# A change to a kernel

A Trainium2 kernel in Tile for eight cores. Each change is traced through the code before it is run; then its result is given, and at the end why.

## The inputs

From the reference program:

~~~python
D_MODEL = 1024
BATCH = 1
SEQ = 1024
DEPTH = 2
HEAD_DIM = 128
HEADS_PER_GROUP = 4
ATT_PATTERNS = ((128, 1), (512, 4), (2048, 16))
N_GROUPS = 3
N_ATT_HEADS = N_GROUPS * HEADS_PER_GROUP
ATT_QKV_WIDTH = N_ATT_HEADS * HEAD_DIM
ATT_OUT_WIDTH = HEADS_PER_GROUP * HEAD_DIM
ATT_BLOCK = 64
NEG_INF = -1e30
LRU_WIDTH = D_MODEL
LRU_BLOCKS = 4
LRU_BLOCK_WIDTH = LRU_WIDTH // LRU_BLOCKS
CONV_WIDTH = 4
CONV_LEFT = 2
RG_C = 8.0
NORM_EPS = 1e-6
IN_WIDTH = 3 * ATT_QKV_WIDTH + ATT_OUT_WIDTH + 2 * LRU_WIDTH + 2 * D_MODEL
kernel_name = "hybrid_dilated_attn_rglru_encoder"
_drawn_inputs = setup_float32
def setup_float32(seed: int = 0) -> dict:
    key = jax.random.key(0)
    ks = jax.random.split(key, 16)
    f32 = jnp.float32
    nrm = lambda k, shp, scale: jax.random.normal(k, shp, f32) * scale
    a_init = jax.random.uniform(ks[11], (DEPTH, 2, LRU_WIDTH), f32, 0.9, 0.999)
    p0 = a_init ** (1.0 / RG_C)
    return {
        "x": nrm(ks[0], (BATCH, SEQ, D_MODEL), 1.0),
        "norm_g": 1.0 + nrm(ks[1], (DEPTH, D_MODEL), 0.1),
        "w_in": nrm(ks[2], (DEPTH, D_MODEL, IN_WIDTH), D_MODEL ** -0.5),
        "b_gate": nrm(ks[3], (DEPTH, 2 * D_MODEL), 0.1),
        "conv_w": nrm(ks[4], (DEPTH, CONV_WIDTH, LRU_WIDTH), CONV_WIDTH ** -0.5),
        "conv_b": nrm(ks[5], (DEPTH, LRU_WIDTH), 0.05),
        "rg_w_a": nrm(ks[6], (DEPTH, 2, LRU_BLOCKS, LRU_BLOCK_WIDTH, LRU_BLOCK_WIDTH), LRU_BLOCK_WIDTH ** -0.5),
        "rg_b_a": nrm(ks[7], (DEPTH, 2, LRU_WIDTH), 0.1),
        "rg_w_x": nrm(ks[8], (DEPTH, 2, LRU_BLOCKS, LRU_BLOCK_WIDTH, LRU_BLOCK_WIDTH), LRU_BLOCK_WIDTH ** -0.5),
        "rg_b_x": nrm(ks[9], (DEPTH, 2, LRU_WIDTH), 0.1),
        "rg_lam": jnp.log(p0) - jnp.log1p(-p0),
        "w_o_att": nrm(ks[12], (DEPTH, ATT_OUT_WIDTH, D_MODEL), ATT_OUT_WIDTH ** -0.5),
        "w_o_lru": nrm(ks[13], (DEPTH, LRU_WIDTH, D_MODEL), LRU_WIDTH ** -0.5),
        "w_out": nrm(ks[14], (DEPTH, D_MODEL, D_MODEL), D_MODEL ** -0.5),
        "final_g": 1.0 + nrm(ks[15], (D_MODEL,), 0.1),
    }
def setup_float32(seed=0):
    import zlib
    import numpy as np
    out = dict(_drawn_inputs(seed))
    spreads = {}
    factors = {'rg_b_a': 5.793, 'rg_b_x': 3.164}
    for name, (base, spread) in spreads.items():
        noise = np.random.default_rng([zlib.crc32(name.encode()), seed]).standard_normal(out[name].shape)
        drawn = base * np.exp(spread * noise) if base else spread * noise
        out[name] = __import__('jax').numpy.asarray(drawn.astype(out[name].dtype))
    for name, factor in factors.items():
        out[name] = (out[name] * factor).astype(out[name].dtype)
    return out
def setup_inputs():
    return {k: jnp.asarray(v).astype(jnp.bfloat16) for k, v in setup_float32(0).items()}
~~~

## The kernel

This version passes the check below. Parts that the changes do not touch are left out, as marked.

~~~python
import numpy as np
import ml_dtypes
import concourse.bass as bass
from concourse import mybir
from concourse.libnrt import PhysicalAddress, get_dma_mask_from_physical, logical_to_physical_core_id
AF = mybir.ActivationFunctionType
ALU = mybir.AluOpType
BF = mybir.dt.bfloat16
F32 = mybir.dt.float32
GROUPS = [list(range(8))]
S = 1024
D = 1024
MASKED = 1e30
PIECES = ((0,), (1,), (2, 3), (4, 5), (6, 7))
WHERE = {k: (i, j) for i, ks in enumerate(PIECES) for j, k in enumerate(ks)}
CQ, CK, CV, CGA, CXL, CGL, CGT = 0, 1536, 3072, 4608, 5120, 6144, 7168
def input_shard_spec():
    return {"x": (None, ("core_a", "core_b", "hbm"), None)}
def _dist_tables():
    out = np.full((2, 128, 2048), MASKED, np.float32)
    i = np.arange(128)[:, None]
    for p in range(2):
        t = out[p]
        band = lambda d, u: np.where(np.abs(d) <= 64, u * np.abs(d), MASKED)
        for r in range(2):
            j = np.arange(256)[None, :]
            jq = 2 * i + r
            t[:, 512 * r : 512 * r + 256] = band(2 * (j - jq), 1)
            t[:, 512 * r + 256 : 512 * r + 512] = band(2 * (j - jq) + 1 - 2 * p, 1)
            for s in range(2):
                jh = (256 if s == 0 else -32) + np.arange(32)[None, :]
                o = 1024 + 64 * (2 * s + r)
                t[:, o : o + 32] = band(2 * (jh - jq), 1)
                t[:, o + 32 : o + 64] = band(2 * (jh - jq) + 1 - 2 * p, 1)
        for s in range(2):
            ik = (128 if s == 0 else -64) + np.arange(64)[None, :]
            t[:, 1280 + 64 * s : 1344 + 64 * s] = band(ik - i, 4)
            d2 = np.abs(np.arange(256)[None, :] - 128 * s - i)
            t[:, 1536 + 256 * s : 1792 + 256 * s] = np.where(d2 % 4 == 0, 4 * d2, MASKED)
        t[:, 1408:1536] = band(np.arange(128)[None, :] - i, 4)
    return out.astype(ml_dtypes.bfloat16)
def _slope_table():
    out = np.zeros((8, 128, 4), np.float32)
    for c in range(8):
        for g in range(3):
            out[c, :, g] = -(2.0 ** (-8.0 * (g * 4 + c // 2 + 1) / 12.0))
    return out
def kernel(tc, ins, outs):
    nc = tc.nc
    with (
        tc.sbuf_pool(name="const", bufs=1) as cp,
        tc.sbuf_pool(name="wts", bufs=1) as wp,
        tc.sbuf_pool(name="act", bufs=1) as ap,
        tc.psum_pool(name="ps", bufs=1) as pp,
    ):
        _body(tc, nc, ins, outs, cp, wp, ap, pp)
def _body(tc, nc, ins, outs, cp, wp, ap, pp):
    V, A, G, T, SP = nc.vector, nc.scalar, nc.gpsimd, nc.tensor, nc.sync
# ... lines 59 to 62 left out
    def edge(later, earlier, sync=False):
        kind = mybir.DependencyClass.Sync if sync else mybir.DependencyClass.NoSync
        tc.add_manual_dep(later.ins, earlier.ins.name, mybir.DependencyInfo(kind, mybir.DependencyReason.DATA), reason="order")
    def order(*seq):
        for a, b in zip(seq, seq[1:]):
            edge(b, a)
    def pj(shape=(128, 512), dt=F32):
        return pp.tile(list(shape), dt, name="pj", tag="pj", bufs=4)
    xT = cp.tile([128, 8, 128], BF, name="xT")
    x1 = cp.tile([128, 8, 128], BF, name="x1")
    xb = ap.tile([128, 1024], BF, name="xb", tag="P", bufs=2)
    A.dma_start(out=xb[:], in_=ins["x"][0, :, :])
    ident = cp.tile([128, 128], BF, name="ident")
    A.dma_start(out=ident[:], in_=ident_d[:, :])
    prow = cp.tile([128, 128], BF, name="prow")
# ... lines 78 to 93 left out
    def load(**kw):
        ld = SP.dma_start(**kw)
        if late[0] is not None:
            edge(ld, late[0], sync=True)
        if depth[0] and len(chain) >= depth[0]:
            edge(ld, chain[-depth[0]], sync=True)
        chain.append(ld)
    r0 = 0
    rows = {}
    def load_rows(key, src, n, eng=None):
        nonlocal r0
        if eng is None:
            load(out=prow[r0 : r0 + n, :], in_=src)
        else:
            eng.dma_start(out=prow[r0 : r0 + n, :], in_=src)
        rows[key] = r0
        r0 += n
    load_rows("ng", ins["norm_g"][:, :].rearrange("l (k p) -> (l k) p", p=128), 16, A)
    prm = cp.tile([128, 128], F32, name="prm")
    W = [dict(), dict()]
    def ldw(l, key, col, bufs=2):
        t = wp.tile([128, 8, 128], BF, name="w_" + key, tag="w_" + key, bufs=1)
        load(out=t[:], in_=w_in[l, :, col].rearrange("(k p) f -> p k f", p=128))
        W[l][key] = t
    def load_first(l):
        ldw(l, "xo", bass.ds(own + CXL, 128))
        ldw(l, "gl", bass.ds(own + CGL, 128))
        if l == 0:
            load_rows("cwo", ins["conv_w"][:, :, bass.ds(own, 128)].rearrange("l j c -> (l j) c"), 8)
            load_rows("cbo", ins["conv_b"][:, bass.ds(own, 128)], 2)
            load_rows("ba", ins["rg_b_a"][:, :, bass.ds(own, 128)].rearrange("l j c -> (l j) c"), 4)
            load_rows("bx", ins["rg_b_x"][:, :, bass.ds(own, 128)].rearrange("l j c -> (l j) c"), 4)
            load_rows("lam", ins["rg_lam"][:, :, bass.ds(own, 128)].rearrange("l j c -> (l j) c"), 4)
            load_rows("bgo", ins["b_gate"][:, bass.ds(own, 128)], 2)
            load_rows("bgl", ins["b_gate"][:, bass.ds(own + 1024, 128)], 2)
    def load_local(l):
        ldw(l, "k0", bass.ds(hoff + CK, 128))
        ldw(l, "v0", bass.ds(hoff + CV, 128))
    def load_mid(l):
        ldw(l, "q0", bass.ds(hoff + CQ, 128))
        ldw(l, "ga", bass.ds(hoff + CGA, 128))
        lw = wp.tile([128, 2, 2, 2, 128], BF, name="w_lru", tag="w_lru", bufs=1)
        for m, key in enumerate(("rg_w_a", "rg_w_x")):
            for hf, ro in enumerate((ownc, othc)):
                load(
                    out=lw[:, m, :, hf, :],
                    in_=ins[key][l, :, :, :, bass.ds(ownc, 128)]
                    .rearrange("d n p c -> (n p) d c")[bass.ds(blk + ro, 128), :, :],
                )
        W[l]["lru"] = lw
    def load_more(l):
        ldw(l, "k1", bass.ds(hoff + (CK + 512), 128))
        ldw(l, "q1", bass.ds(hoff + (CQ + 512), 128))
        ldw(l, "k2", bass.ds(hoff + (CK + 1024), 128))
    def load_rest(l):
        ldw(l, "q2", bass.ds(hoff + (CQ + 1024), 128))
        t = wp.tile([128, 8, 256], BF, name="w_v12", tag="w_v12", bufs=1)
        for g in range(2):
            load(
                out=t[:, :, g * 128 : g * 128 + 128],
                in_=w_in[l, :, bass.ds(hoff + (CV + 512 + 512 * g), 128)].rearrange("(k p) f -> p k f", p=128),
            )
        W[l]["v12"] = t
        ldw(l, "gt0", bass.ds(own + CGT, 128))
        ldw(l, "gt1", bass.ds(own + (CGT + 1024), 128))
    def load_big(l):
        for key, nm, n in (("ol", "w_o_lru", 8), ("oa", "w_o_att", 4), ("out", "w_out", 8)):
            t = wp.tile([128, n, 1024], BF, name="w_" + key, tag="w_" + key, bufs=1)
            for c in range(n // 2):
                load(out=t[:, 2 * c : 2 * c + 2, :],
                     in_=ins[nm][l, c * 256 : c * 256 + 256, :].rearrange("(k p) f -> p k f", p=128))
            W[l][key] = t
    load_first(0)
    bias = cp.tile([128, 4, 1024], F32, name="bias")
    dist = ap.tile([128, 2048], BF, name="dist", tag="z", bufs=2)
    slope = cp.tile([128, 4], F32, name="slope")
    def tables(s_, act):
        done = []
        def put(s_, r_, c0, n, o, g):
            dst, src = bias[:, 2 * s_ + r_, c0 : c0 + n], dist[:, o : o + n]
            if act:
                done.append(A.activation(out=dst, in_=src, func=AF.Copy, scale=slope[:, g : g + 1]))
            else:
                done.append(G.tensor_scalar(out=dst, in0=src, scalar1=slope[:, g : g + 1], scalar2=1.0, op0=ALU.mult, op1=ALU.mult))
        for r_ in range(2):
            put(s_, r_, 0, 512, 512 * r_, 0)
            put(s_, r_, 512, 64, 1024 + 64 * (2 * s_ + r_), 0)
            put(s_, r_, 576, 64, 1280 + 64 * s_, 1)
            put(s_, r_, 640, 128, 1408, 1)
            put(s_, r_, 768, 256, 1536 + 256 * s_, 2)
        return done
    hident = cp.tile([128, 128], BF, name="hident")
    halve = V.tensor_scalar(out=hident[:], in0=ident[:], scalar1=0.5, scalar2=None, op0=ALU.mult)
    dident = cp.tile([128, 128], BF, name="dident")
    psel = cp.tile([128, 32], F32, name="psel")
    pick = [V.tensor_tensor(out=psel[:], in0=ident[:, 0:32], in1=ident[:, 32:64], op=ALU.add)]
    for c in (2, 3):
        pick.append(V.tensor_tensor(out=psel[:], in0=psel[:], in1=ident[:, 32 * c : 32 * c + 32], op=ALU.add))
    double = V.tensor_scalar(out=dident[:], in0=ident[:], scalar1=2.0, scalar2=None, op0=ALU.mult)
    cst = cp.tile([128, 4], F32, name="cst")
# ... lines 194 to 197 left out
    ones = cp.tile([128, 128], BF, name="ones")
    V.memset(ones[:], 1.0)
    idle = ap.tile([128, 512], BF, name="idle", tag="xl", bufs=1)
    V.memset(idle[:], 0.0)
    warm = pp.tile([128, 512], F32, name="warm", tag="sc", bufs=2)
    for _ in range(5):
        T.matmul(warm[:], lhsT=idle[:, 0:128], rhs=idle[:], start=True, stop=True)
    ng = cp.tile([128, 16], F32, name="ng")
    pst = pj((128, 128), BF)
    T.transpose(pst[:, 0:16], prow[0:16, :], ident[0:16, 0:16])
    V.tensor_copy(out=ng[:], in_=pst[:, 0:16])
    A.preload_act_table_set("natural_log_exp_and_others")
    snts = []
    def send_piece(l, pc, src):
        ks = PIECES[pc]
        n = len(ks)
        xo = ap.tile([128, n, 128], BF, name="xo%d" % pc, tag="xo%d" % pc, bufs=1)
        snt = V.tensor_tensor(out=xo[:], in0=src,
                        in1=ng[:, 8 * l + ks[0] : 8 * l + ks[0] + n].unsqueeze(2).to_broadcast([128, n, 128]), op=ALU.mult)
        snts.append(snt)
        if l == 0 and pc == 0:
            for pid_ in pids:
                edge(snt, pid_)
        return xo
    def rstd_row(sq, behind=None):
        ps = pp.tile([128, 128], F32, name="rs", tag="sc", bufs=2)
        for k in range(8):
            mm = T.matmul(ps[:], lhsT=ones[:], rhs=sq[:, k, :], start=(k == 0), stop=(k == 7))
            if k == 0 and behind is not None:
                edge(mm, behind)
        rsb = ap.tile([128, 128], F32, name="rsb", tag="rsb", bufs=1)
        A.activation(out=rsb[:], in_=ps[:], func=AF.Ln, bias=cst[:, 2:3])
        A.activation(out=rsb[:], in_=rsb[:], func=AF.Exp, scale=-0.5)
        return rsb
    def gather(snd, sq, first):
        NP = len(PIECES)
        ev = [ap.tile([128, 8, len(ks), 128], BF, name="ev%d" % pc, tag="ev%d" % pc, bufs=1) for pc, ks in enumerate(PIECES)]
        evr = ap.tile([128, 8, 128], F32, name="evr", tag="gs", bufs=1)
        with tc.collective(replica_groups=GROUPS, shared_outs=[e[:] for e in ev] + [evr[:]], sems=NP + 1) as cc:
            def piece(pc):
                return cc.remote_dma_broadcast_einops(ev[pc][:], snd[pc][:], remote_sem=cc.sems[pc], repeat="R p k t -> S p R k t")
# ... lines 239 to 247 left out
        return ev, evr, trig
    def pair_send(src, dst):
        with tc.collective(replica_groups=GROUPS, shared_outs=[dst[:]], sems=1, alternate_barrier_sems=True) as cc:
            n = 0
            for arm in tc.SwitchCoreId([mybir.EngineType.Pool], n=128):
                peer = arm.logical ^ 1
                pa = PhysicalAddress.from_phys(logical_to_physical_core_id(peer, arm.node_id_4, trn_type="TRN2"))
                mask = get_dma_mask_from_physical(arm.pa.phys, pa.phys)
                n = bin(mask).count("1")
                cc.remote_dma(dst[:], src[:], remote_sem=cc.sems[0], pid=pa.pnc, routing_id=pa.rid, dma_engine_mask=mask)
            cc.wait_inc(cc.sems[0], n, acquire=[dst[:]])
    def a2a(src, dst, pat="R p S f -> S p R f"):
        with tc.collective(replica_groups=GROUPS, shared_outs=[dst[:]], sems=1) as cc:
            inc = cc.remote_dma_broadcast_einops(dst[:], src[:], remote_sem=cc.sems[0], rearrange=pat)
            cc.wait_inc(cc.sems[0], inc, acquire=[dst[:]])
            return cc.last_trigger
    def params(behind):
        pst = pp.tile([128, 128], BF, name="pst", tag="sc", bufs=2)
        edge(T.transpose(pst[:], prow[:], ident[:]), behind)
        first = V.tensor_copy(out=prm[:], in_=pst[:])
        hb = cp.tile([128, 128], F32, name="hb")
        rest = [V.tensor_scalar(out=hb[:], in0=prm[:], scalar1=0.5, scalar2=None, op0=ALU.mult)]
        lam = rows["lam"]
        sp4 = cp.tile([128, 8], F32, name="sp4")
        A.activation(out=sp4[:, 0:4], in_=prm[:, lam : lam + 4], func=AF.Abs)
        A.activation(out=sp4[:, 0:4], in_=sp4[:, 0:4], func=AF.Exp, scale=-1.0)
        A.activation(out=sp4[:, 0:4], in_=sp4[:, 0:4], func=AF.Ln, bias=1.0)
        rest.append(V.tensor_scalar(out=sp4[:, 4:8], in0=prm[:, lam : lam + 4], scalar1=-1.0, scalar2=0.0, op0=ALU.mult, op1=ALU.max))
        rest.append(V.tensor_add(out=sp4[:, 0:4], in0=sp4[:, 0:4], in1=sp4[:, 4:8]))
        rest.append(V.tensor_scalar(out=sp4[:, 0:4], in0=sp4[:, 0:4], scalar1=-4.0, scalar2=None, op0=ALU.mult))
        return hb, sp4, first, rest
    fg = cp.tile([128, 256], BF, name="fg")
    hb = sp4 = None
    pids = []
    for eng, par in ((V, vpar), (G, gpar)):
        scr = cp.tile([128, 2], F32, name="scr%d" % len(pids))
# ... lines 284 to 286 left out
    sq0 = ap.tile([128, 8, 128], BF, name="sq0", tag="junk", bufs=1)
    for pc, ks in enumerate(PIECES):
        n = len(ks)
        pt = pj((128, n, 128), BF)
# ... lines 291 to 299 left out
        A.activation(out=sq0[:, ks[0] : ks[0] + n, :], in_=pt[:], func=AF.Square, scale=1.0 / 32.0)
        A.copy(out=xT[:, ks[0] : ks[0] + n, :], in_=pt[:])
    for _ in range(4):
        wm = T.matmul(warm[:], lhsT=idle[:, 0:128], rhs=idle[:], start=True, stop=True)
        edge(wm, tp)
    for l in range(2):
        w = W[l]
        ps4 = [pj() for _ in range(4)]
        def piece_in(ev, steps):
            for pc, key in steps:
                for nh in range(2):
                    for k in PIECES[pc]:
                        mm = T.matmul(ps4[nh if key == "xo" else 2 + nh][:], lhsT=w[key][:, k, :],
                                      rhs=ev[pc][:, 4 * nh : 4 * nh + 4, WHERE[k][1], :], start=(k == 0), stop=(k == 7))
            return mm
# ... lines 315 to 327 left out
        def full_k(wt, nh, k, ps):
            return T.matmul(ps[:], lhsT=wt[:, k, :], rhs=ev[WHERE[k][0]][:, 4 * nh : 4 * nh + 4, WHERE[k][1], :], start=(k == 0), stop=(k == 7))
        def full(wt, nh, ps):
            for k in range(8):
                full_k(wt, nh, k, ps)
# ... lines 333 to 339 left out
        mm = piece_in(ev, ((0, "gl"), (1, "xo"), (1, "gl"), (2, "xo"), (3, "xo"), (2, "gl")))
# ... lines 341 to 343 left out
        xp = [ap.tile([128, len(ks), 512], BF, name="xp%d" % pc, tag="xp%d" % pc, bufs=1) for pc, ks in enumerate(PIECES)]
# ... lines 345 to 354 left out
        gr = ap.tile([128, 1024], BF, name="gr", tag="h0", bufs=1)
        for nh in range(2):
            rawg.append(A.copy(out=gr[:, 512 * nh : 512 * nh + 512], in_=ps4[2 + nh][:]))
            grs = G.tensor_tensor(out=gr[:, 512 * nh : 512 * nh + 512], in0=gr[:, 512 * nh : 512 * nh + 512], in1=rsf[:, 512 * nh : 512 * nh + 512], op=ALU.mult)
        def half(wt, ps, behind=None):
            for k in range(8):
                mm = T.matmul(ps[:], lhsT=wt[:, k, :], rhs=xp[WHERE[k][0]][:, WHERE[k][1], :], start=(k == 0), stop=(k == 7))
                if k == 0 and behind is not None:
                    edge(mm, behind)
            return mm
        xl = ap.tile([128, 1028], BF, name="xl", tag="xl", bufs=1)
# ... lines 366 to 370 left out
        xc = ap.tile([128, 1024], BF, name="xc", tag="xc", bufs=1)
        xco = ap.tile([128, 1024], BF, name="xco", tag="xco", bufs=1)
        cw = rows["cwo"] + 4 * l
        cb = rows["cbo"] + l
        acc = ap.tile([128, 1024], F32, name="cacc", tag="cacc", bufs=1)
# ... lines 376 to 386 left out
        sg = ap.tile([128, 1024], BF, name="sg", tag="sg", bufs=1)
        for nh in range(2):
            th = ap.tile([128, 512], BF, name="th", tag="th", bufs=2)
# ... lines 390 to 392 left out
        qT = ap.tile([128, 3, 2, 256], BF, name="qT", tag="qT", bufs=1)
        kv = ap.tile([128, 1024], BF, name="kv", tag="kv", bufs=1)
        kvo = ap.tile([128, 1024], BF, name="kvo", tag="kvo", bufs=1)
        kp = ap.tile([128, 2, 2, 256], BF, name="kp", tag="kp", bufs=1)
        v12 = ap.tile([128, 2, 2, 256], BF, name="v12", tag="v12", bufs=1)
        vc = ap.tile([128, 2, 2, 128], BF, name="vc", tag="vc", bufs=1)
        ps = pj()
        half(w["k0"], ps)
        rawk = A.copy(out=kv[:, 0:512], in_=ps[:])
        ps = pj((128, 4, 128))
# ... lines 403 to 407 left out
        if l == 0:
            order(rawk, *tables(0, True))
# ... lines 410 to 418 left out
        if l == 0:
            order(scale, *tables(1, False))
        q0mm = []
        def qproj(g):
            ps = pj()
            mm = half(w["q%d" % g], ps, v0mm)
            if g == 0:
                q0mm.append(mm)
            if g == 2:
                return A.activation(out=qT[:, g].rearrange("d r i -> d i r"), in_=ps[:].rearrange("d (i r) -> d i r", r=2),
                                    func=AF.Copy, scale=128.0 ** -0.5)
            return V.tensor_scalar(out=qT[:, g].rearrange("d r i -> d i r"), in0=ps[:].rearrange("d (i r) -> d i r", r=2),
                            scalar1=128.0 ** -0.5, scalar2=None, op0=ALU.mult)
        def kproj(g):
            ps = pj()
            half(w["k%d" % g], ps)
            return V.tensor_copy(out=kp[:, g - 1].rearrange("d r i -> d i r"), in_=ps[:].rearrange("d (i r) -> d i r", r=2))
        evq0 = qproj(0)
        tanhs = []
        sa = ap.tile([128, 2, 256], BF, name="sa", tag="sa", bufs=1)
        ps = pj()
        half(w["ga"], ps, q0mm[0])
        th = ap.tile([128, 512], BF, name="th", tag="th", bufs=2)
        tanhs.append(A.activation(out=th[:], in_=ps[:], func=AF.Tanh, scale=0.5))
        for scale in scales:
            edge(scale, tanhs[0])
        asilu = V.scalar_tensor_tensor(out=sa[:].rearrange("d r i -> d i r"), in0=th[:].rearrange("d (i r) -> d i r", r=2), scalar=1.0,
                               in1=ps[:].rearrange("d (i r) -> d i r", r=2), op0=ALU.add, op1=ALU.mult)
        hs = []
        tr = {}
        for m in range(2):
            for d in range(2):
                t = ap.tile([128, 1024], BF if m else F32, name="t%d%d" % (m, d), tag="t%d%d" % (m, d), bufs=1)
# ... lines 452 to 467 left out
        evv = []
        for r in range(2):
            ps = pj((128, 2, 256))
            for c in range(2):
                for k in range(8):
                    vmm = T.matmul(ps[:, c, :], lhsT=xp[WHERE[k][0]][:, WHERE[k][1], 256 * c + r : 256 * c + r + 255 : 2], rhs=w["v12"][:, k, :],
                             start=(k == 0), stop=(k == 7))
            evv.append(A.copy(out=v12[:, r], in_=ps[:]))
# ... lines 476 to 484 left out
        for d in range(2):
            a, ix = tr[0, d], tr[1, d]
            sq = ap.tile([128, 1024], F32, name="sq", tag=("cacc", "z")[d], bufs=1 + d)
            sqs.append(V.scalar_tensor_tensor(out=sq[:], in0=a[:], scalar=1.0 - 2.0 ** -24, in1=a[:], op0=ALU.min, op1=ALU.mult))
            logs.append(A.activation(out=sq[:], in_=sq[:], func=AF.Ln, scale=-1.0, bias=1.0))
            mu = ap.tile([128, 1024], BF, name="mu", tag="mu", bufs=2)
# ... lines 491 to 494 left out
            h = ap.tile([128, 1024], BF, name="h%d" % d, tag="h%d" % d, bufs=1)
# ... lines 496 to 499 left out
        yl = ap.tile([128, 8, 128], BF, name="yl", tag="yl", bufs=1)
        gated = V.tensor_tensor(out=yl[:].rearrange("p a b -> p (a b)"), in0=hs[0][:], in1=sg[:], op=ALU.mult)
# ... lines 502 to 507 left out
        rl = ap.tile([128, 8, 128], BF, name="rl", tag="rl", bufs=1)
        a2a(yl, rl)
        for s in range(2):
            hr, hc = (0, 2) if s == 0 else (96, 1)
            for r in range(2):
                vc1 = V.tensor_copy(out=vc[0:32, s, r, :], in_=kv[hr : hr + 32, 512 + 128 * hc : 640 + 128 * hc])
                G.tensor_copy(out=vc[32:64, s, r, :], in_=kvo[hr : hr + 32, 512 + 128 * hc : 640 + 128 * hc])
                edge(vc1, gated)
                h1 = 0 if s == 0 else 64
                vc2 = V.tensor_copy(out=vc[64:128, s, r, :], in_=v12[h1 : h1 + 64, r, 1 - s, 0:128])
                edge(vc2, gated)
        ya = ap.tile([128, 8, 64], BF, name="ya", tag="ya", bufs=1)
        def scores(s, r):
            q = lambda g: qT[:, g, r, 128 * s : 128 * s + 128]
            sc = pp.tile([128, 1024], F32, name="sc", tag="sc", bufs=2)
            lo = 256 if s == 0 else 224
            l1 = 128 if s == 0 else 64
            for o, src in enumerate((kv, kvo)):
                smm = T.matmul(sc[:, 256 * o : 256 * o + 256], lhsT=q(0), rhs=src[:, 256 * s : 256 * s + 256], start=True, stop=True)
                edge(smm, vmm)
                T.matmul(sc[:, 512 + 32 * o : 544 + 32 * o], lhsT=q(0), rhs=src[:, lo : lo + 32], start=True, stop=True)
            T.matmul(sc[:, 576:640], lhsT=q(1), rhs=kp[:, 0, r, l1 : l1 + 64], start=True, stop=True)
            T.matmul(sc[:, 640:768], lhsT=q(1), rhs=kp[:, 0, r, 128 * s : 128 * s + 128], start=True, stop=True)
            T.matmul(sc[:, 768:1024], lhsT=q(2), rhs=kp[:, 1, r, :], start=True, stop=True)
            z = ap.tile([128, 1024], F32, name="z", tag=("z", "z", "t00", "t01")[2 * s + r], bufs=(2, 2, 1, 1)[2 * s + r])
            st = ap.tile([128, 4], F32, name="st", tag="st", bufs=4)
            ttr = V.tensor_tensor_reduce(out=z[:], in0=sc[:], in1=bias[:, 2 * s + r, :], scale=-1.0, scalar=3e38,
                                   op0=ALU.add, op1=ALU.min, accum_out=st[:, 0:1])
            edge(ttr, gated)
            P = ap.tile([128, 1024], BF, name="P", tag=("P", "mu")[s], bufs=2)
            A.activation(out=P[:], in_=z[:], func=AF.Exp, scale=-1.0, bias=st[:, 0:1], accum_out=st[:, 1:2])
            V.reciprocal(out=st[:, 2:3], in_=st[:, 1:2])
            dg = ap.tile([128, 128], BF, name="dg", tag="dg", bufs=4)
            V.tensor_scalar(out=dg[:], in0=hident[:], scalar1=st[:, 2:3], scalar2=None, op0=ALU.mult)
            return P, dg
        def mix(s, r, P, dg):
            PT = ap.tile([128, 8, 128], BF, name="PT", tag="PT", bufs=2)
            for hh in range(2):
                pt = pj((128, 4, 128))
                for c in range(4):
                    cc_ = 4 * hh + c
                    T.matmul(pt[:, c, :], lhsT=P[:, cc_ * 128 : cc_ * 128 + 128], rhs=dg[:], start=True, stop=True)
                if hh == 0:
                    last = A.copy(out=PT[:, 0:4, :], in_=pt[:])
                else:
                    V.tensor_copy(out=PT[:, 4:8, :], in_=pt[:])
            return PT, last
        def mixv(s, r, PT):
            chunks = [src[:, 512 + 256 * s + 128 * c : 640 + 256 * s + 128 * c] for src in (kv, kvo) for c in range(2)] + [
                vc[:, s, r, :], v12[:, r, s, 0:128], v12[:, r, 0, 128:256], v12[:, r, 1, 128:256]]
            po = pj((128, 128))
            for c in range(8):
                T.matmul(po[:], lhsT=chunks[c], rhs=PT[:, c, :], start=(c == 0), stop=(c == 7))
            V.tensor_tensor(out=ya[:, 4 * s : 4 * s + 4, r::2],
                            in0=po[:].rearrange("d (a b) -> d a b", a=4),
                            in1=sa[:, r, 128 * s : 128 * s + 128].rearrange("d (a b) -> d a b", a=4), op=ALU.mult)
        gsm = ap.tile([128, 8, 2, 128], BF, name="gs", tag="gs", bufs=1)
        tg = ap.tile([128, 8, 2, 128], BF, name="tg", tag="tg", bufs=1)
        def gate(m, nh):
            brow = rows["bgo" if m == 0 else "bgl"] + l
            ps = pj()
            full(w["gt%d" % m], nh, ps)
            act = A.activation(out=gsm[:, 4 * nh : 4 * nh + 4, m, :], in_=ps[:].rearrange("p (r t) -> p r t", r=4), func=AF.Tanh,
                               scale=0.5, bias=hb[:, brow : brow + 1])
            for lg in logs:
                edge(act, lg)
            return act
        ml = ap.tile([128, 8, 128], F32, name="ml", tag="cacc", bufs=1)
        lps = {}
        def lru_out(*fs):
            for ff in fs:
                f4, f = ff // 4, ff % 4
                if f == 0:
                    lps[f4] = pj((128, 4, 128))
                for c in range(8):
                    T.matmul(lps[f4][:, f, :], lhsT=w["ol"][:, c, ff * 128 : ff * 128 + 128], rhs=rl[:, c, :], start=(c == 0), stop=(c == 7))
                if f == 3:
                    V.scalar_tensor_tensor(out=ml[:, 4 * f4 : 4 * f4 + 4, :], in0=tg[:, 4 * f4 : 4 * f4 + 4, 1, :], scalar=1.0,
                                           in1=lps[f4][:], op0=ALU.add, op1=ALU.mult)
        t0 = scores(0, 0)
        t1 = scores(0, 1)
        gate(1, 0)
        gate(1, 1)
        t2 = scores(1, 0)
        gate(0, 0)
        p0 = mix(0, 0, *t0)
        t3 = scores(1, 1)
        p1 = mix(0, 1, *t1)
        last = gate(0, 1)
        edge(A.preload_act_table_set("natural_log_exp_and_others"), last)
        ra = ap.tile([128, 8, 64], BF, name="ra", tag="ra", bufs=1)
        with tc.collective(replica_groups=GROUPS, shared_outs=[tg[:], ra[:]], sems=2) as cc:
            inc = cc.remote_dma_broadcast_einops(tg[:], gsm[:], remote_sem=cc.sems[0], rearrange="R p S m f -> S p R m f")
            cc.wait_inc(cc.sems[0], inc, acquire=[tg[:]])
            mixv(0, 0, p0[0])
            mixv(0, 1, p1[0])
            p2 = mix(1, 0, *t2)
            lru_out(0)
            p3 = mix(1, 1, *t3)
            lru_out(1)
            mixv(1, 0, p2[0])
            mixv(1, 1, p3[0])
# ... lines 610 to 613 left out
        if l == 1:
            for h in range(4):
                fin = ap.tile([128, 7, 256], BF, name="fin%d" % h, tag=("z", "ev2", "ev3", "ev4")[h], bufs=(2, 1, 1, 1)[h])
                fill = G.memset(fin[:], 0.0) if h % 2 else A.copy(out=fin[:].rearrange("p r f -> p (r f)"), in_=bias[:].rearrange("p a f -> p (a f)")[:, 0:1792])
# ... lines 618 to 624 left out
        mg = ap.tile([128, 8, 128], BF, name="mg", tag="k0", bufs=1)
        for f2 in range(4):
            ps = pj((128, 2, 128)) if f2 == 2 else pp.tile([128, 2, 128], F32, name="oa", tag="sc", bufs=2)
# ... lines 628 to 632 left out
            ma = ap.tile([128, 2, 128], F32, name="ma", tag="ma", bufs=3)
            V.scalar_tensor_tensor(out=ma[:], in0=tg[:, fa : fa + 2, 0, :], scalar=1.0, in1=ps[:], op0=ALU.add, op1=ALU.mult)
            (V if f2 > 1 else G).tensor_tensor(out=mg[:, fa : fa + 2, :], in0=ma[:], in1=ml[:, fa : fa + 2, :], op=ALU.add)
        if l == 0:
            pf = [pj((128, len(ks), 128)) for ks in PIECES[:4]] + [pp.tile([128, 2, 128], F32, name="pf", tag="sc", bufs=2)]
            snd = []
            sq0 = ap.tile([128, 8, 128], BF, name="sq0", tag="junk", bufs=1)
# ... lines 640 to 645 left out
            for pc, ks in enumerate(PIECES):
                n, kk = len(ks), slice(ks[0], ks[0] + len(ks))
                xw = ap.tile([128, n, 128], F32, name="xw", tag="ma", bufs=3)
# ... lines 649 to 654 left out
        else:
            pso = [pj((128, 256)) for _ in range(4)]
            psq = pp.tile([128, 4], F32, name="psq", tag="sc", bufs=2)
            ssq = ap.tile([128, 4], F32, name="ssq", tag="ssq")
            junk = ap.tile([128, 4, 256], BF, name="junk", tag="junk", bufs=1)
            rs = ap.tile([128, 4], F32, name="rso", tag="rso")
            yo = ap.tile([128, 4, 256], BF, name="yo", tag="kv", bufs=1)
            yg = ap.tile([128, 4, 256], F32, name="yg", tag="cacc", bufs=1)
            def norm(q):
                for c in range(4):
                    T.matmul(psq[32 * c : 32 * c + 32, q : q + 1], lhsT=psel[:], rhs=ssq[:, q : q + 1], start=True, stop=True)
                A.activation(out=rs[:, q : q + 1], in_=psq[:, q : q + 1], func=AF.Ln, bias=cst[:, 2:3])
                A.activation(out=rs[:, q : q + 1], in_=rs[:, q : q + 1], func=AF.Exp, scale=-0.5, bias=cst[:, 3:4])
                V.tensor_scalar(out=yo[:, q, :], in0=yg[:, q, :], scalar1=rs[:, q : q + 1], scalar2=None, op0=ALU.mult)
# ... lines 669 to 711 left out
~~~

## The check

Each version is built for the chip and then run in the instruction-level simulator with its race detector on. The run must end, and the outputs must be finite and agree with the reference within bounds. A version can fail by a data race, a semaphore race, a deadlock, NaN or inf, wrong values, a read of memory that it has not written, or a refusal by the build. The simulator fills memory that was never written with NaN and refuses most reads of bytes that still belong to an earlier tile. Tile gives a tile its slot at its first write; tiles of one tag take their slots in the order in which the code first writes them, while other ready work may be reordered; a deadlock over slots is found when the kernel is built. The race detector takes semaphore waits and drains, with what follows from them, as order. Queue order serves between TensorE's matmuls and transposes, except in the row-tile case below; on another engine it does not order a compute instruction's write after an earlier compute instruction's read, whatever the distance. It also counts as data races, when nothing orders them, two engines on one PSUM bank and 32-partition quadrant, reads included; two matmuls from different row tiles of one tiling mode into one bank and quadrant; and two Pool instructions in which different Q7 cores both read or both write the same 16 partitions, the cores being counted from each operand's start partition. A wait on an engine's compute instruction covers its earlier compute instructions. Most reads of SBUF or PSUM bytes last written under another tensor's name are refused, padding included.

## Change 1, to the kernel above

~~~diff
--- before.py
+++ after.py
@@ -13,31 +13,31 @@
 MASKED = 1e30
 PIECES = ((0,), (1,), (2, 3), (4, 5), (6, 7))
 WHERE = {k: (i, j) for i, ks in enumerate(PIECES) for j, k in enumerate(ks)}
+HALO = (128, 96, 224, 192)
 CQ, CK, CV, CGA, CXL, CGL, CGT = 0, 1536, 3072, 4608, 5120, 6144, 7168
 def input_shard_spec():
     return {"x": (None, ("core_a", "core_b", "hbm"), None)}
 def _dist_tables():
-    out = np.full((2, 128, 2048), MASKED, np.float32)
-    i = np.arange(128)[:, None]
+    out = np.full((2, 128, 1664), MASKED, np.float32)
+    m = np.arange(128)[:, None]
+    n = m % 32
+    jo = 4 * n + m // 32
+    c = np.arange(128)[None, :]
+    band = lambda d, u: np.where(np.abs(d) <= 64, u * np.abs(d), MASKED)
     for p in range(2):
-        t = out[p]
-        band = lambda d, u: np.where(np.abs(d) <= 64, u * np.abs(d), MASKED)
-        for r in range(2):
-            j = np.arange(256)[None, :]
-            jq = 2 * i + r
-            t[:, 512 * r : 512 * r + 256] = band(2 * (j - jq), 1)
-            t[:, 512 * r + 256 : 512 * r + 512] = band(2 * (j - jq) + 1 - 2 * p, 1)
-            for s in range(2):
-                jh = (256 if s == 0 else -32) + np.arange(32)[None, :]
-                o = 1024 + 64 * (2 * s + r)
-                t[:, o : o + 32] = band(2 * (jh - jq), 1)
-                t[:, o + 32 : o + 64] = band(2 * (jh - jq) + 1 - 2 * p, 1)
-        for s in range(2):
-            ik = (128 if s == 0 else -64) + np.arange(64)[None, :]
-            t[:, 1280 + 64 * s : 1344 + 64 * s] = band(ik - i, 4)
-            d2 = np.abs(np.arange(256)[None, :] - 128 * s - i)
-            t[:, 1536 + 256 * s : 1792 + 256 * s] = np.where(d2 % 4 == 0, 4 * d2, MASKED)
-        t[:, 1408:1536] = band(np.arange(128)[None, :] - i, 4)
+        o = out[p]
+        o[:, 0:128] = band(2 * (c - jo), 1)
+        o[:, 128:256] = band(2 * (c - jo) + 1 - 2 * p, 1)
+        for t in range(4):
+            jq = 128 * t + jo
+            h = HALO[t] + np.concatenate([np.arange(32), 160 + np.arange(32)])[None, :]
+            o[:, 256 + 128 * t : 320 + 128 * t] = band(2 * (h - jq), 1)
+            o[:, 320 + 128 * t : 384 + 128 * t] = band(2 * (h - jq) + 1 - 2 * p, 1)
+            dn = np.abs(c - 32 * t - n)
+            o[:, 1024 + 128 * t : 1152 + 128 * t] = np.where(dn % 2 == 0, 8 * dn, MASKED)
+        for t in range(2):
+            o[:, 768 + 128 * t : 896 + 128 * t] = band(c - 64 * t - jo // 2, 4)
+            o[:, 1536 + 64 * t : 1600 + 64 * t] = band((128, 64)[t] + c[:, 0:64] - 64 * (t + 1) - jo // 2, 4)
     return out.astype(ml_dtypes.bfloat16)
 def _slope_table():
     out = np.zeros((8, 128, 4), np.float32)
@@ -164,23 +164,24 @@
                      in_=ins[nm][l, c * 256 : c * 256 + 256, :].rearrange("(k p) f -> p k f", p=128))
             W[l][key] = t
     load_first(0)
-    bias = cp.tile([128, 4, 1024], F32, name="bias")
-    dist = ap.tile([128, 2048], BF, name="dist", tag="z", bufs=2)
+    bias = cp.tile([128, 4, 704], F32, name="bias")
+    dist = ap.tile([128, 1664], BF, name="dist", tag="z", bufs=2)
     slope = cp.tile([128, 4], F32, name="slope")
-    def tables(s_, act):
+    def tables(ts, act):
         done = []
-        def put(s_, r_, c0, n, o, g):
-            dst, src = bias[:, 2 * s_ + r_, c0 : c0 + n], dist[:, o : o + n]
+        def put(t, c0, n, o, g):
+            dst, src = bias[:, t, c0 : c0 + n], dist[:, o : o + n]
             if act:
                 done.append(A.activation(out=dst, in_=src, func=AF.Copy, scale=slope[:, g : g + 1]))
             else:
                 done.append(G.tensor_scalar(out=dst, in0=src, scalar1=slope[:, g : g + 1], scalar2=1.0, op0=ALU.mult, op1=ALU.mult))
-        for r_ in range(2):
-            put(s_, r_, 0, 512, 512 * r_, 0)
-            put(s_, r_, 512, 64, 1024 + 64 * (2 * s_ + r_), 0)
-            put(s_, r_, 576, 64, 1280 + 64 * s_, 1)
-            put(s_, r_, 640, 128, 1408, 1)
-            put(s_, r_, 768, 256, 1536 + 256 * s_, 2)
+        for t in ts:
+            put(t, 0, 256, 0, 0)
+            put(t, 256, 128, 256 + 128 * t, 0)
+            put(t, 384, 128, 768 + 128 * (t % 2), 1)
+            put(t, 512, 128, 1024 + 128 * t, 2)
+            if t in (1, 2):
+                put(t, 640, 64, 1472 + 64 * t, 1)
         return done
     hident = cp.tile([128, 128], BF, name="hident")
     halve = V.tensor_scalar(out=hident[:], in0=ident[:], scalar1=0.5, scalar2=None, op0=ALU.mult)
@@ -197,6 +198,10 @@
     V.memset(cst[:, 3:4], float(np.log(0.5)))
     ones = cp.tile([128, 128], BF, name="ones")
     V.memset(ones[:], 1.0)
+    vc = cp.tile([128, 4, 128], BF, name="vc")
+    G.memset(vc[:], 0.0)
+    vh = cp.tile([128, 2, 2, 128], BF, name="vh")
+    G.memset(vh[:], 0.0)
     idle = ap.tile([128, 512], BF, name="idle", tag="xl", bufs=1)
     V.memset(idle[:], 0.0)
     warm = pp.tile([128, 512], F32, name="warm", tag="sc", bufs=2)
@@ -390,12 +395,13 @@
             A.activation(out=th[:], in_=gr[:, 512 * nh : 512 * nh + 512], func=AF.Tanh, scale=0.5)
             silu = V.scalar_tensor_tensor(out=sg[:, 512 * nh : 512 * nh + 512], in0=th[:], scalar=1.0, in1=gr[:, 512 * nh : 512 * nh + 512], op0=ALU.add, op1=ALU.mult)
             order(conv, silu)
-        qT = ap.tile([128, 3, 2, 256], BF, name="qT", tag="qT", bufs=1)
+        qT = ap.tile([128, 3, 4, 4, 32], BF, name="qT", tag="qT", bufs=1)
         kv = ap.tile([128, 1024], BF, name="kv", tag="kv", bufs=1)
         kvo = ap.tile([128, 1024], BF, name="kvo", tag="kvo", bufs=1)
-        kp = ap.tile([128, 2, 2, 256], BF, name="kp", tag="kp", bufs=1)
-        v12 = ap.tile([128, 2, 2, 256], BF, name="v12", tag="v12", bufs=1)
-        vc = ap.tile([128, 2, 2, 128], BF, name="vc", tag="vc", bufs=1)
+        kp1 = ap.tile([128, 2, 256], BF, name="kp1", tag="kp1", bufs=1)
+        kp2 = ap.tile([128, 4, 128], BF, name="kp2", tag="kp2", bufs=1)
+        v1 = ap.tile([128, 2, 2, 128], BF, name="v1", tag="v1", bufs=1)
+        v2 = ap.tile([128, 4, 128], BF, name="v2", tag="v2", bufs=1)
         ps = pj()
         half(w["k0"], ps)
         rawk = A.copy(out=kv[:, 0:512], in_=ps[:])
@@ -406,7 +412,7 @@
         evv0 = A.copy(out=kv[:, 512:1024].rearrange("p (c d) -> p c d", c=4), in_=ps[:])
         pair_send(kv, kvo)
         if l == 0:
-            order(rawk, *tables(0, True))
+            order(rawk, *tables((0, 1), True))
         scales = []
         for pc, ks in enumerate(PIECES):
             for j in range(len(ks)):
@@ -417,33 +423,34 @@
                 if pc > 2:
                     scales.append(scale)
         if l == 0:
-            order(scale, *tables(1, False))
+            order(scale, *tables((2, 3), False))
         q0mm = []
+        perm = lambda a: a.rearrange("d (n u) -> d u n", u=4)
         def qproj(g):
             ps = pj()
             mm = half(w["q%d" % g], ps, v0mm)
             if g == 0:
                 q0mm.append(mm)
             if g == 2:
-                return A.activation(out=qT[:, g].rearrange("d r i -> d i r"), in_=ps[:].rearrange("d (i r) -> d i r", r=2),
-                                    func=AF.Copy, scale=128.0 ** -0.5)
-            return V.tensor_scalar(out=qT[:, g].rearrange("d r i -> d i r"), in0=ps[:].rearrange("d (i r) -> d i r", r=2),
+                return A.activation(out=qT[:, g], in_=ps[:].rearrange("d (t n u) -> d t u n", t=4, u=4), func=AF.Copy, scale=128.0 ** -0.5)
+            return V.tensor_scalar(out=qT[:, g], in0=ps[:].rearrange("d (t n u) -> d t u n", t=4, u=4),
                             scalar1=128.0 ** -0.5, scalar2=None, op0=ALU.mult)
         def kproj(g):
             ps = pj()
             half(w["k%d" % g], ps)
-            return V.tensor_copy(out=kp[:, g - 1].rearrange("d r i -> d i r"), in_=ps[:].rearrange("d (i r) -> d i r", r=2))
+            if g == 2:
+                return V.tensor_copy(out=kp2[:], in_=perm(ps[:]))
+            return V.tensor_copy(out=kp1[:].rearrange("d r i -> d i r"), in_=ps[:].rearrange("d (i r) -> d i r", r=2))
         evq0 = qproj(0)
         tanhs = []
-        sa = ap.tile([128, 2, 256], BF, name="sa", tag="sa", bufs=1)
+        sa = ap.tile([128, 512], BF, name="sa", tag="sa", bufs=1)
         ps = pj()
         half(w["ga"], ps, q0mm[0])
         th = ap.tile([128, 512], BF, name="th", tag="th", bufs=2)
         tanhs.append(A.activation(out=th[:], in_=ps[:], func=AF.Tanh, scale=0.5))
         for scale in scales:
             edge(scale, tanhs[0])
-        asilu = V.scalar_tensor_tensor(out=sa[:].rearrange("d r i -> d i r"), in0=th[:].rearrange("d (i r) -> d i r", r=2), scalar=1.0,
-                               in1=ps[:].rearrange("d (i r) -> d i r", r=2), op0=ALU.add, op1=ALU.mult)
+        asilu = V.scalar_tensor_tensor(out=sa[:], in0=th[:], scalar=1.0, in1=ps[:], op0=ALU.add, op1=ALU.mult)
         hs = []
         tr = {}
         for m in range(2):
@@ -466,13 +473,14 @@
         evk2 = kproj(2)
         evq2 = qproj(2)
         evv = []
-        for r in range(2):
-            ps = pj((128, 2, 256))
-            for c in range(2):
+        for g in range(2):
+            ps = pj((128, 4, 128))
+            for c in range(4):
+                first_, step = ((256 * (c % 2) + c // 2, 2) if g == 0 else (c, 4))
                 for k in range(8):
-                    vmm = T.matmul(ps[:, c, :], lhsT=xp[WHERE[k][0]][:, WHERE[k][1], 256 * c + r : 256 * c + r + 255 : 2], rhs=w["v12"][:, k, :],
-                             start=(k == 0), stop=(k == 7))
-            evv.append(A.copy(out=v12[:, r], in_=ps[:]))
+                    vmm = T.matmul(ps[:, c, :], lhsT=xp[WHERE[k][0]][:, WHERE[k][1], first_ : first_ + 127 * step + 1 : step],
+                                   rhs=w["v12"][:, k, 128 * g : 128 * g + 128], start=(k == 0), stop=(k == 7))
+            evv.append(A.copy(out=(v2[:] if g else v1[:].rearrange("p r c d -> p (r c) d")), in_=ps[:]))
         pre = A.preload_act_table_set("natural_log_exp_and_others")
         for t_ in tanhs:
             edge(pre, t_)
@@ -507,60 +515,77 @@
         order(pre, exs[0], exs[1], logs[0], mus[0], logs[1], mus[1], evq2, evv[0], evv[1])
         rl = ap.tile([128, 8, 128], BF, name="rl", tag="rl", bufs=1)
         a2a(yl, rl)
-        for s in range(2):
-            hr, hc = (0, 2) if s == 0 else (96, 1)
+        for base, src, eng in ((0, kv, V), (64, kvo, G)):
+            srcv = src[:, 512:1024].rearrange("p (c d) -> p c d", c=4)
+            for dst, o in ((vc[base : base + 32, 1:3, :], srcv[96:128, 0:2, :]), (vc[base + 32 : base + 64, 1:3, :], srcv[0:32, 2:4, :]),
+                           (vc[base : base + 32, 0, :], srcv[0:32, 1, :]), (vc[base + 32 : base + 64, 3, :], srcv[96:128, 2, :])):
+                cp_ = eng.tensor_copy(out=dst, in_=o)
+                if eng is V:
+                    edge(cp_, gated)
+        edge(V.tensor_copy(out=vh[64:128, 0], in_=v1[0:64, :, 1, :]), gated)
+        edge(V.tensor_copy(out=vh[64:128, 1], in_=v1[64:128, :, 0, :]), gated)
+        ya = ap.tile([128, 8, 64], BF, name="ya", tag="ya", bufs=1)
+        def scores(*ts):
+            scs = [pp.tile([128, 1024], F32, name="sc", tag="sc", bufs=2) for _ in ts]
+            for t, sc in zip(ts, scs):
+                q0 = qT[:, 0, t].rearrange("d u n -> d (u n)")
+                for o, src in enumerate((kv, kvo)):
+                    smm = T.matmul(sc[:, 128 * o : 128 * o + 128], lhsT=q0, rhs=src[:, 128 * t : 128 * t + 128], start=True, stop=True)
+                    edge(smm, vmm)
+                    smm = T.matmul(sc[:, 256 + 64 * o : 320 + 64 * o], lhsT=q0,
+                             rhs=src[:, HALO[t] : HALO[t] + 320].rearrange("d (a b) -> d a b", a=2)[:, :, 0:32], start=True, stop=True)
+            for t, sc in zip(ts, scs):
+                def tiled(c0, n, g, keys):
+                    for u in range(4):
+                        mm = T.matmul(sc[32 * u : 32 * u + 32, c0 : c0 + n], lhsT=qT[:, g, t, u, :], rhs=keys(u), start=True, stop=True)
+                        edge(mm, smm)
+                tiled(384, 128, 1, lambda u: kp1[:, u % 2, 128 * (t // 2) : 128 * (t // 2) + 128])
+                tiled(512, 128, 2, lambda u: kp2[:, u, :])
+                if t in (1, 2):
+                    tiled(640, 64, 1, lambda u: kp1[:, u % 2, 192 - 64 * t : 256 - 64 * t])
+            out = []
+            for t, sc in zip(ts, scs):
+                n = 704 if t in (1, 2) else 640
+                z = ap.tile([128, 704], F32, name="z", tag=("z", "z", "t00", "t01")[t], bufs=(2, 2, 1, 1)[t])
+                st = ap.tile([128, 4], F32, name="st", tag="st", bufs=4)
+                ttr = V.tensor_tensor_reduce(out=z[:, 0:n], in0=sc[:, 0:n], in1=bias[:, t, 0:n], scale=-1.0, scalar=3e38,
+                                             op0=ALU.add, op1=ALU.min, accum_out=st[:, 0:1])
+                edge(ttr, gated)
+                P = ap.tile([128, 704], BF, name="P", tag=("P", "P", "mu", "mu")[t], bufs=2)
+                A.activation(out=P[:, 0:n], in_=z[:, 0:n], func=AF.Exp, scale=-1.0, bias=st[:, 0:1], accum_out=st[:, 1:2])
+                V.reciprocal(out=st[:, 2:3], in_=st[:, 1:2])
+                dg = ap.tile([128, 128], BF, name="dg", tag="dg", bufs=4)
+                V.tensor_scalar(out=dg[:], in0=hident[:], scalar1=st[:, 2:3], scalar2=None, op0=ALU.mult)
+                out.append((t, P, dg))
+            return out
+        def mix(t, P, dg):
+            PT = ap.tile([128, 6, 128], BF, name="PT", tag="PT", bufs=2)
+            for cs in ((0, 1, 2), (3, 4, 5)):
+                if t in (0, 3):
+                    cs = [c for c in cs if c < 5]
+                pt = pj((128, len(cs), 128))
+                for i, c in enumerate(cs):
+                    c0 = min(128 * c, 576)
+                    T.matmul(pt[:, i, :], lhsT=P[:, c0 : c0 + 128], rhs=dg[:], start=True, stop=True)
+                if cs[0] == 0:
+                    A.copy(out=PT[:, 0:3, :], in_=pt[:])
+                else:
+                    V.tensor_copy(out=PT[:, 3 : 3 + len(cs), :], in_=pt[:])
+            return t, PT
+        def mixv(t, PT):
+            po = pj((128, 128))
+            T.matmul(po[:], lhsT=kv[:, 512 + 128 * t : 640 + 128 * t], rhs=PT[:, 0, :], start=True, stop=False)
+            T.matmul(po[:], lhsT=kvo[:, 512 + 128 * t : 640 + 128 * t], rhs=PT[:, 1, :], start=False, stop=False)
+            cls = lambda a: a.rearrange("d (b r n) -> d r b n", b=2, r=2)
             for r in range(2):
-                vc1 = V.tensor_copy(out=vc[0:32, s, r, :], in_=kv[hr : hr + 32, 512 + 128 * hc : 640 + 128 * hc])
-                G.tensor_copy(out=vc[32:64, s, r, :], in_=kvo[hr : hr + 32, 512 + 128 * hc : 640 + 128 * hc])
-                edge(vc1, gated)
-                h1 = 0 if s == 0 else 64
-                vc2 = V.tensor_copy(out=vc[64:128, s, r, :], in_=v12[h1 : h1 + 64, r, 1 - s, 0:128])
-                edge(vc2, gated)
-        ya = ap.tile([128, 8, 64], BF, name="ya", tag="ya", bufs=1)
-        def scores(s, r):
-            q = lambda g: qT[:, g, r, 128 * s : 128 * s + 128]
-            sc = pp.tile([128, 1024], F32, name="sc", tag="sc", bufs=2)
-            lo = 256 if s == 0 else 224
-            l1 = 128 if s == 0 else 64
-            for o, src in enumerate((kv, kvo)):
-                smm = T.matmul(sc[:, 256 * o : 256 * o + 256], lhsT=q(0), rhs=src[:, 256 * s : 256 * s + 256], start=True, stop=True)
-                edge(smm, vmm)
-                T.matmul(sc[:, 512 + 32 * o : 544 + 32 * o], lhsT=q(0), rhs=src[:, lo : lo + 32], start=True, stop=True)
-            T.matmul(sc[:, 576:640], lhsT=q(1), rhs=kp[:, 0, r, l1 : l1 + 64], start=True, stop=True)
-            T.matmul(sc[:, 640:768], lhsT=q(1), rhs=kp[:, 0, r, 128 * s : 128 * s + 128], start=True, stop=True)
-            T.matmul(sc[:, 768:1024], lhsT=q(2), rhs=kp[:, 1, r, :], start=True, stop=True)
-            z = ap.tile([128, 1024], F32, name="z", tag=("z", "z", "t00", "t01")[2 * s + r], bufs=(2, 2, 1, 1)[2 * s + r])
-            st = ap.tile([128, 4], F32, name="st", tag="st", bufs=4)
-            ttr = V.tensor_tensor_reduce(out=z[:], in0=sc[:], in1=bias[:, 2 * s + r, :], scale=-1.0, scalar=3e38,
-                                   op0=ALU.add, op1=ALU.min, accum_out=st[:, 0:1])
-            edge(ttr, gated)
-            P = ap.tile([128, 1024], BF, name="P", tag=("P", "mu")[s], bufs=2)
-            A.activation(out=P[:], in_=z[:], func=AF.Exp, scale=-1.0, bias=st[:, 0:1], accum_out=st[:, 1:2])
-            V.reciprocal(out=st[:, 2:3], in_=st[:, 1:2])
-            dg = ap.tile([128, 128], BF, name="dg", tag="dg", bufs=4)
-            V.tensor_scalar(out=dg[:], in0=hident[:], scalar1=st[:, 2:3], scalar2=None, op0=ALU.mult)
-            return P, dg
-        def mix(s, r, P, dg):
-            PT = ap.tile([128, 8, 128], BF, name="PT", tag="PT", bufs=2)
-            for hh in range(2):
-                pt = pj((128, 4, 128))
-                for c in range(4):
-                    cc_ = 4 * hh + c
-                    T.matmul(pt[:, c, :], lhsT=P[:, cc_ * 128 : cc_ * 128 + 128], rhs=dg[:], start=True, stop=True)
-                if hh == 0:
-                    last = A.copy(out=PT[:, 0:4, :], in_=pt[:])
-                else:
-                    V.tensor_copy(out=PT[:, 4:8, :], in_=pt[:])
-            return PT, last
-        def mixv(s, r, PT):
-            chunks = [src[:, 512 + 256 * s + 128 * c : 640 + 256 * s + 128 * c] for src in (kv, kvo) for c in range(2)] + [
-                vc[:, s, r, :], v12[:, r, s, 0:128], v12[:, r, 0, 128:256], v12[:, r, 1, 128:256]]
-            po = pj((128, 128))
-            for c in range(8):
-                T.matmul(po[:], lhsT=chunks[c], rhs=PT[:, c, :], start=(c == 0), stop=(c == 7))
-            V.tensor_tensor(out=ya[:, 4 * s : 4 * s + 4, r::2],
-                            in0=po[:].rearrange("d (a b) -> d a b", a=4),
-                            in1=sa[:, r, 128 * s : 128 * s + 128].rearrange("d (a b) -> d a b", a=4), op=ALU.mult)
+                T.matmul(cls(po[:])[:, r], lhsT=v1[:, r, t // 2, :], rhs=cls(PT[:, 3, :])[:, r], start=False, stop=False)
+                if t in (1, 2):
+                    T.matmul(cls(po[:])[:, r], lhsT=vh[:, t - 1, r, :], rhs=cls(PT[:, 5, :])[:, r], start=False, stop=False)
+            for u in range(4):
+                T.matmul(po[:, 32 * u : 32 * u + 32], lhsT=v2[:, u, :], rhs=PT[:, 4, 32 * u : 32 * u + 32], start=False, stop=False)
+            T.matmul(po[:], lhsT=vc[:, t, :], rhs=PT[:, 2, :], start=False, stop=True)
+            V.tensor_tensor(out=perm(ya[:].rearrange("d s j -> d (s j)")[:, 128 * t : 128 * t + 128]), in0=po[:].rearrange("d (u n) -> d u n", u=4),
+                            in1=perm(sa[:, 128 * t : 128 * t + 128]), op=ALU.mult)
         gsm = ap.tile([128, 8, 2, 128], BF, name="gs", tag="gs", bufs=1)
         tg = ap.tile([128, 8, 2, 128], BF, name="tg", tag="tg", bufs=1)
         def gate(m, nh):
@@ -584,29 +609,27 @@
                 if f == 3:
                     V.scalar_tensor_tensor(out=ml[:, 4 * f4 : 4 * f4 + 4, :], in0=tg[:, 4 * f4 : 4 * f4 + 4, 1, :], scalar=1.0,
                                            in1=lps[f4][:], op0=ALU.add, op1=ALU.mult)
-        t0 = scores(0, 0)
-        t1 = scores(0, 1)
+        t0, t1 = scores(0, 1)
         gate(1, 0)
         gate(1, 1)
-        t2 = scores(1, 0)
+        t2, t3 = scores(2, 3)
         gate(0, 0)
-        p0 = mix(0, 0, *t0)
-        t3 = scores(1, 1)
-        p1 = mix(0, 1, *t1)
+        p0 = mix(*t0)
+        p1 = mix(*t1)
         last = gate(0, 1)
         edge(A.preload_act_table_set("natural_log_exp_and_others"), last)
         ra = ap.tile([128, 8, 64], BF, name="ra", tag="ra", bufs=1)
         with tc.collective(replica_groups=GROUPS, shared_outs=[tg[:], ra[:]], sems=2) as cc:
             inc = cc.remote_dma_broadcast_einops(tg[:], gsm[:], remote_sem=cc.sems[0], rearrange="R p S m f -> S p R m f")
             cc.wait_inc(cc.sems[0], inc, acquire=[tg[:]])
-            mixv(0, 0, p0[0])
-            mixv(0, 1, p1[0])
-            p2 = mix(1, 0, *t2)
+            mixv(*p0)
+            mixv(*p1)
+            p2 = mix(*t2)
             lru_out(0)
-            p3 = mix(1, 1, *t3)
+            p3 = mix(*t3)
             lru_out(1)
-            mixv(1, 0, p2[0])
-            mixv(1, 1, p3[0])
+            mixv(*p2)
+            mixv(*p3)
             inc = cc.remote_dma_broadcast_einops(ra[:], ya[:], remote_sem=cc.sems[1], rearrange="R p S f -> S p R f")
             cc.wait_inc(cc.sems[1], inc, acquire=[ra[:]])
             sent = cc.last_trigger
@@ -614,7 +637,7 @@
         if l == 1:
             for h in range(4):
                 fin = ap.tile([128, 7, 256], BF, name="fin%d" % h, tag=("z", "ev2", "ev3", "ev4")[h], bufs=(2, 1, 1, 1)[h])
-                fill = G.memset(fin[:], 0.0) if h % 2 else A.copy(out=fin[:].rearrange("p r f -> p (r f)"), in_=bias[:].rearrange("p a f -> p (a f)")[:, 0:1792])
+                fill = G.memset(fin[:], 0.0) if h % 2 else A.copy(out=fin[:].rearrange("p r f -> p (r f)").rearrange("p (a f) -> p a f", a=4), in_=bias[:, :, 0:448])
                 edge(fill, sent)
                 fins.append(fin)
         if l == 0:
~~~

### Trace

1. Hunks in order.
   - Tables: `HALO` is added and `_dist_tables` goes to [2,128,1664] with rows m = 32u+n and query jo = 4n+u.
   - `bias` goes to [128,4,704], `dist` to 1664 columns (tag z), and `tables` runs per tile t, (0,1) on A and (2,3) on G.
   - `vc` and `vh` move to the const pool and are zeroed by G.
   - `qT` becomes [128,3,4,4,32]; `kp` splits into `kp1`/`kp2`, `v12` into `v1`/`v2`; `sa` becomes flat.
   - The V projections become two loops of four chunks. The `vc`/`vh` copies are rewritten.
   - `scores(*ts)` takes two tiles at a time and uses 32-column PE tiles. `mix` uses 5 or 6 chunks. `mixv` accumulates on column subsets.
   - The call order changes, and the `fin` fill reads `bias[:, :, 0:448]`.

2. Do the table offsets meet the readers? The `dist` columns are 0:256 in-tile, 256+128t up to 768, 768+128(t%2) up to 1024, 1024+128t up to 1536, and 1536:1664 extras. `put(t, 640, 64, 1472 + 64 * t, 1)` gives 1536 for t=1 and 1600 for t=2. All bounds meet exactly. The line that loads `dist` is left out.

3. Group 0 keys. `src[:, HALO[t] : HALO[t] + 320]` split by a=2 has rows of 160, with the first 32 of each kept.
   - t=0 gives 128–159 and 288–319; the second run is at least 161 from any query, so it is masked.
   - t=1 gives 96–127 and 256–287.
   - t=2 gives 224–255 and 384–415.
   - t=3 gives 192–223 (masked) and 352–383.
   
   The band is |2Δ| ≤ 64, so 32 each side is exactly enough. The highest column is 415, inside K's 512. The rhs is [128,2,32] against an output of 64 columns. The element counts agree, as with `ps4[...][:]` of 512 columns fed by a [128,4,128] view.

4. Group 1. The query has index i = 64t + jo//2 and residue u%2. The keys are `kp1[:, u % 2, 128 * (t // 2) : ...]`, so the difference is c − 64(t%2) − jo//2, as in the table. For t=1 the queries span 64–127 and need keys up to 191; the extra is 128–191 and the table has 128+c−64−jo//2. For t=2 the extra is 64–127 and the table has 64+c−128−jo//2. For t=0 the reach is 0–127, and for t=3 it is 128–255, so each is covered by its block.

5. Group 2. `kp2[:, u, n']` holds key 4n'+u, and the query is 4(32t+n)+u. The old table kept d2%4==0 with weight 4·d2, where d2 = 2·dn; the new one keeps dn even with 8·dn. These are the same set and the same value. The maximum 8·126 = 1008 is 16·63, which bf16 holds exactly.

6. Values. In `v1`, `first_` for c = 0,1,2,3 is 0, 256, 1, 257 with step 2, and the last slice end is 257+255 = 512. The output index r·2+c holds residue r, half c. For `v2` the ends are c+509, at most 512. Each PSUM tile is 4·128 fp32, one bank; each chunk finishes its eight k before the next `start`, so bits cleared later harm no partial sum. `vc` rows 0–31 and 32–63 hold the two own halo runs: `srcv[96:128, 0:2]` is tokens 96–127 and 224–255, `srcv[0:32, 2:4]` is 256–287 and 384–415, t=0 takes 128–159 and t=3 takes 352–383. The partner's rows sit at 64–127, matching score columns 320–383. The unfilled blocks are zeros from the memset.

7. Does chunk 5 count keys twice? `c0 = min(128 * c, 576)` takes P columns 576–703. Columns 576–639 repeat half of group 2, but they meet `vh[0:64]`, which only `G.memset(vh[:], 0.0)` writes. Columns 640–703 meet `v1[0:64, :, 1, :]` (i 128–191) for t=1 and `v1[64:128, :, 0, :]` (64–127) for t=2. Nothing is counted twice. For t=0 and t=3 only chunks 0–4 run, and P, z, sc and bias are read below 640, all written.

8. PSUM in `scores`. Columns 0:512 are one bank and 512:704 the next; no matmul crosses. The outputs at partitions 0, 32, 64 and 96 with K=128 are column tiles of one row tile, so the row-tile rule is not touched. Every matmul there is start and stop at once: the Trainium skill's page on PSUM says `first_mm` clears bits, not data, so columns 0:384 keep their scores when 384:512 is written. The V read is of a whole tile under Tile's tracking. While `ttr` reads one sc tile, TensorE writes the other, in other banks.

9. PSUM in `mixv`. The first matmul covers all 128 columns with start=True; the rest, with start=False, hit columns whose bits are set. `cls` maps column 32(2b+r)+n to class r = u%2, the right residue for `v1[:, r]`. The `v2` step writes 32u:32u+32 per u. The last matmul covers everything. One bank is opened once, so the partial-column additions are sound.

10. Output order. The write goes to flat 128t+4n+u of `ya`, with `sa` flat under the same `perm`. The old write put token 256s+64a+2b+r at the same flat place. No permutation is left over.

11. Could slots lock? `scores(0, 1)` first-writes two sc tiles; `scores(2, 3)` needs only the first two `ttr` reads done. Four P (two tags of 2), four st, four dg and four z are live at once, and each has a slot. PT has two slots; p2 follows `mixv(*p0)`. `edge(mm, smm)` points backward in code. No cycle appears.

12. Pool: the memset of `vc` writes partitions 64–79 with core 4, and the later copy to `vc[64:96]` writes them with core 0. Is that pair ordered? Tile records the WAW on `vc`. Also `grs`, a later Pool instruction, is read by ScalarE's tanh, then V's `silu` and `gated`, and `a2a(yl, rl)`, which stands before the copies only in the code, has to wait for that. Where its wait sits is not printed in full. Among themselves the four G copies use cores 0 and 1 on partition starts 0, 64 and 96 throughout, always counted alike. V's copies of `vc` cover other partitions. In layer 1 the rewrites follow layer 0's TensorE reads, tracked by Tile.

13. Legality: copies start at 0, 32, 64 or 96; G touches only SBUF; PSUM operands appear once per V instruction; access patterns have at most three free dimensions. The `fin` fill reads columns below 448, written for all four t, with 4·448 = 1792. Space: `bias` falls by 5120 B per partition while `vh` adds 1024 B.

14. Weighing: indices, masks, values and accumulation all agree, and no fault was found. The riskiest new access is the Pool rewrite of `vc` after its memset, closed by the tracked WAW. Next is chunk 5, closed by `G.memset(vh[:], 0.0)`. The forecast is a pass.

Verdict before the run: it passes the check (chance of passing: 80 in 100).

### Result

The version passed the check.

## Why change 1 passed

A near version read memory that it had not written, or went out of bounds:

~~~text
concourse.bass_interp.WorkerFailure: Worker process crashed during simulation: 2 (exit code 1), 7 (exit code 1), 8 (exit code 1)
Worker 2 raised RuntimeError: Attempt to read data for sbuf tensor bias_133 (id: 14) accessed memory that's partially uninitialized
(The other workers' errors are in this exception's `raised`, and on stderr.)
~~~

From that version to this one:

~~~diff
--- before.py
+++ after.py
@@ -638,5 +638,5 @@
             for h in range(4):
                 fin = ap.tile([128, 7, 256], BF, name="fin%d" % h, tag=("z", "ev2", "ev3", "ev4")[h], bufs=(2, 1, 1, 1)[h])
-                fill = G.memset(fin[:], 0.0) if h % 2 else A.copy(out=fin[:].rearrange("p r f -> p (r f)"), in_=bias[:].rearrange("p a f -> p (a f)")[:, 0:1792])
+                fill = G.memset(fin[:], 0.0) if h % 2 else A.copy(out=fin[:].rearrange("p r f -> p (r f)").rearrange("p (a f) -> p a f", a=4), in_=bias[:, :, 0:448])
                 edge(fill, sent)
                 fins.append(fin)
~~~

The place most easily broken is the narrowed `bias` together with its late reader, the `fin` fill. `tables` writes columns 0:256, 256:384, 384:512 and 512:640 for every t, but `put(t, 640, 64, 1472 + 64 * t, 1)` runs only under `if t in (1, 2)`. So `bias[:, 0, 640:704]` and `bias[:, 3, 640:704]` are never written.

The score path respects this: `n = 704 if t in (1, 2) else 640` bounds its read of `bias`. The fill now reads `bias[:, :, 0:448]`, which is 4·448 = 1792 columns, all written.

The near version differs only there. It read the flattened rows `[:, 0:1792]`: 704 of t=0, 704 of t=1 and 384 of t=2. That includes the unwritten `bias[:, 0, 640:704]`, the only unwritten columns in the range, and its message names `bias_133` as "partially uninitialized".

In the kernel before the change the same flat slice was safe, because each row of 1024 was filled completely (512+64+64+128+256). The deciding rule, that bytes never written may as a rule not be read, comes from the check and the message. The simulator pass settles nothing about a chip.

The trace in hindsight. Step 13 decided it: "reads columns below 448, written for all four t, with 4·448 = 1792". It could have said which columns are unwritten: 640:704 of t=0 and t=3. Step 14 ranked the `vc` rewrite as riskiest, whereas the near version broke at the fill.

No step's conclusion is false, but two wordings are. Step 1 says that `vh` moves to the const pool, whereas the diff creates it; step 8 says that the V read is of a whole tile, whereas `ttr` reads `sc[:, 0:n]`, 640 or 704 of 1024 columns. The recounts hold, among them 257+255 = 512, 126·8 = 1008 and 5120 B saved on `bias`.

Step 12 rests partly on a guess, as it says: the code printed does not show where the wait of `a2a(yl, rl)` sits, and its `cc.wait_inc` holds no engine. The pass shows that the detector found the Pool accesses to `vc` ordered, not by which wait. It also settles the column tiles of step 8 in the simulator and the slots of step 11 at the build.

To carry over. When a table's rows are shortened and some columns are written only for some rows, recheck every later reader of the table, above all one that flattens the rows and borrows it as a fill source.
